# A change to a kernel

A Trainium2 kernel in raw Bass. Each change is traced through the code before it is run; then its result is given, and at the end why.

## The inputs

From the reference program:

~~~python
D_MODEL = 1024
BATCH = 1
SEQ = 512
DEPTH = 2
DEC_BATCH = 1
DEC_SEQ = 64
PAST_LEN = 256
CHUNK = 64
Q_BLOCK = 128
ROPE_THETA = 10000.0
NORM_EPS = 1e-6
NEG_INF = -1e30
A_HEADS = 8
A_D_NOPE = 64
A_D_ROPE = 32
A_D_QK = A_D_NOPE + A_D_ROPE
A_D_V = 64
A_D_CQ = 256
A_D_C = 128
A_COLS = A_D_CQ + A_D_C + A_D_ROPE
B_HEADS = 8
B_HD = 64
B_WIDTH = B_HEADS * B_HD
B_W_LORA = 64
B_A_LORA = 64
B_G_LORA = 128
B_PROJ = 3 * B_WIDTH + B_W_LORA + B_A_LORA + B_G_LORA
B_LN_EPS = 64e-5
C_HEADS = 8
C_KV_HEADS = 2
C_HD = 64
C_IDX_HEADS = 8
C_IDX_D = 64
C_TOPK = 256
C_COLS = C_HEADS * C_HD + 2 * C_KV_HEADS * C_HD + C_IDX_HEADS * C_IDX_D + C_IDX_D + C_IDX_HEADS
D_GROUPS = 4
D_WIDTH = 512
D_SPAN = 128
D_COLS = 2 * D_WIDTH
PEER_HEADS = 8
PEER_N_KEYS = 128
PEER_N_EXPERTS = PEER_N_KEYS * PEER_N_KEYS
PEER_DK = 128
PEER_TOPK = 16
PEER_BLOCK = 128
L0_IN = A_COLS + B_PROJ
L1_IN = C_COLS + D_COLS
L0_OUT_IN = A_HEADS * A_D_V + B_WIDTH
L1_OUT_IN = C_HEADS * C_HD + D_WIDTH
~~~

The reference program's inputs, by name, type and shape:

~~~text
x_prompt: float32 [1, 512, 1024]
x_sample: float32 [1, 64, 1024]
cache_a_ckv: float32 [1, 256, 128]
cache_a_krope: float32 [1, 256, 32]
state_b_wkv: float32 [1, 8, 64, 64]
state_b_shift: float32 [1, 1792]
cache_c_k: float32 [1, 256, 2, 64]
cache_c_v: float32 [1, 256, 2, 64]
cache_c_kidx: float32 [1, 256, 64]
l0_norm_mix: float32 [1024]
l0_w_in: float32 [1024, 2208]
a_q_norm: float32 [256]
a_w_uq: float32 [256, 768]
a_kv_norm: float32 [128]
a_w_ukv: float32 [128, 1024]
a_q_gain: float32 [96]
a_k_gain: float32 [96]
b_mu: float32 [1792]
b_w0: float32 [512]
b_w2: float32 [64, 512]
b_a0: float32 [512]
b_a2: float32 [64, 512]
b_g2: float32 [128, 512]
b_kk: float32 [512]
b_ka: float32 [512]
b_rk: float32 [8, 64]
b_ln_g: float32 [512]
b_ln_b: float32 [512]
l0_w_out: float32 [1024, 1024]
l0_norm_ffn: float32 [1024]
l0_peer_wq: float32 [1024, 1024]
l0_peer_keys: float32 [8, 2, 128, 64]
l0_peer_u: float32 [16384, 1024]
l0_peer_v: float32 [16384, 1024]
l1_norm_mix: float32 [1024]
l1_w_in: float32 [1024, 2376]
c_q_gain: float32 [64]
c_k_gain: float32 [64]
c_kidx_gain: float32 [64]
d_ln_g: float32 [512]
d_ln_b: float32 [512]
d_ws: float32 [4, 128, 128]
d_bs: float32 [4, 128]
l1_w_out: float32 [1024, 1024]
l1_norm_ffn: float32 [1024]
l1_peer_wq: float32 [1024, 1024]
l1_peer_keys: float32 [8, 2, 128, 64]
l1_peer_u: float32 [16384, 1024]
l1_peer_v: float32 [16384, 1024]
~~~

## The kernel

This version passes the check below. Parts that the changes do not touch are left out, as marked.

~~~python
from contextlib import ExitStack
import numpy as np
import concourse.bass as bass
from concourse import mybir
P = 128
F32 = mybir.dt.float32
U32 = mybir.dt.uint32
ALU = mybir.AluOpType
ACT = mybir.ActivationFunctionType
AX = mybir.AxisListType
D = 1024
KD = D // P
SEQ, DEC, PAST = 512, 64, 256
NT = 5
TOK = SEQ + DEC
PADT = NT * P
KT7 = 7
EPS = 1e-6
# ... lines 19 to 21 left out
ACOLS = ACQ + AC + AROPE
BH, BHD, BW = 8, 64, 512
BT = 14
# ... lines 25 to 27 left out
CHK = 64
NCH = TOK // CHK
# ... lines 30 to 32 left out
NK = 128
PH, PK = 8, 16
# ... lines 35 to 37 left out
RING = 8
SLOTS = 16
class Signal:
    def __init__(self, handle):
        self.h, self.base = handle, 0
    def at(self, n):
        return self.base + n
    def end(self, n):
        self.base += n
class Chain:
    def __init__(self, eng, signal, base=0):
        self.eng, self.s, self.base, self.n = eng, signal, base, 0
# ... lines 50 to 56 left out
class Roots:
    half = None
    def __init__(self, sig):
        self.asked, self.done, self.n = sig("roots_asked"), sig("roots_done"), 0
# ... lines 61 to 69 left out
    def give(self, pool, i, ap):
        pool.wait_ge(self.asked.h, self.asked.at(i + 1))
        half = self.half[:, 0:1]
        half = half.broadcast_to(list(ap.shape)) if len(ap.shape) == 2 else half
        pool.tensor_tensor(ap, ap, half, ALU.pow).then_inc(self.done.h, 1)
    def end(self):
        self.asked.end(self.n), self.done.end(self.n)
class Room:
    def __init__(self, flat):
        self.flat, self.at = flat, 0
    def take(self, *shape):
        n = int(np.prod(shape))
        v = self.flat[:, self.at:self.at + n]
        self.at += n
        assert self.at <= self.flat.shape[1]
        if len(shape) == 1:
# ... lines 86 to 91 stand in the diff
    ctx = ExitStack()
    with ctx:
        def sb(stack, name, shape, dt=F32):
            return stack.enter_context(nc.sbuf_tensor(name, shape, dt))
        names = {}
        def sig(name):
            if name not in names:
                names[name] = Signal(ctx.enter_context(nc.semaphore(name)))
            return names[name]
        pairs = [ctx.enter_context(nc.psum_tensor(f"banks{i}", [P, 1024], F32)) for i in range(4)]
        bank = [pairs[i // 2][:, 512 * (i % 2):512 * (i % 2) + 512] for i in range(8)]
        X = sb(ctx, "X", [P, NT, D])
        IDN = sb(ctx, "IDN", [P, 130])
        ident = IDN[:, 0:128]
        Roots.half = IDN[:, 128:129]
        own = sb(ctx, "own", [P, OWN])
        ring = sb(ctx, "ring", [P, RING, 2 * D])
        wide = ring[:, :, :].rearrange("p r n -> p (r n)")
        side = own[:, 0:SIDE]
        done = Room(own[:, SIDE:])
        OC, OBT = done.take(NT, 512), done.take(4, PADT)
        lo = ExitStack()
        CST = sb(lo, "CST", [P, 1408])
        BV = sb(lo, "BV", [P, V_MU + BT])
        MIX = sb(lo, "MIX", [P, BT + 4 + 40])
        dve_chain = sig("dve_chain")
        loaded = sig("loaded")
        stored = sig("stored")
        def attention(tag, rows, QT, key_of, V_of, SEL, scale, OUT, prefetch, zero):
            with ExitStack() as st:
# ... lines 122 to 127 left out
                sc, so, mx, ex, tr, pt, rd, pv, fi = (sig(n) for n in (
# ... lines 129 to 133 left out
                with nc.Block() as block:
# ... lines 135 to 141 left out
                    def _(pe):
# ... lines 143 to 149 left out
                        def turn(u):
                            h, j = units[u]
                            pe.wait_ge(ex.h, ex.at(u + 1))
# ... lines 153 to 157 left out
                            mm.then_inc(tr.h, 1)
# ... lines 159 to 178 left out
                    def _(dve):
                        def soft(u):
# ... lines 181 to 183 left out
                            if u >= 3:
                                dve.wait_ge(ex.h, ex.at(u - 2))
# ... lines 186 to 189 left out
                        def finish(u):
                            h, j = units[u]
                            dve.wait_ge(ex.h, ex.at(u + 1))
# ... lines 193 to 206 left out
                    def _(act):
                        def expo(u):
# ... lines 209 to 211 left out
                            if u >= 3:
                                act.wait_ge(tr.h, tr.at(u - 2))
                                act.wait_ge(rd.h, rd.at(u - 2))
                            act.activation(E[:, s, 0:n], S[:, s, 0:n], ACT.Exp, bias=nmx[:, s, :],
                                           accum_out=den[:, s, :]).then_inc(ex.h, 1)
                        def copy(u):
                            h, j = units[u]
                            n = QT_KEYS[j] * P
                            act.wait_ge(tr.h, tr.at(u + 1))
# ... lines 221 to 232 left out
        PA = sb(l0, "PA", [P, NT, ACOLS])
        PB = sb(l0, "PB", [P, BT, TOK])
        big, by = Room(wide), Room(side)
# ... lines 236 to 239 left out
        PC = sb(l0, "PCe", [P, NCH, 4])
        lw = ExitStack()
        W2A, G2 = sb(lw, "W2A", [P, 2, BW]), sb(lw, "G2", [P, BW])
        zl, ll = sig("lora_zeroed"), sig("lora_loaded")
        def prefetch(sp):
            sp.dma_start(CST[:, :], io["cst"]).then_inc(sig("constants_loaded").h, 16)
            sp.wait_ge(zl.h, zl.at(1))
            for dst, src in ((W2A[0:64, 0, :], io["b_w2"]), (W2A[64:P, 1, :], io["b_a2"]), (G2[:, :], io["b_g2"])):
                sp.dma_start(dst, src).then_inc(ll.h, 16)
        def zero(pool):
            pool.memset(W2A[:, :, :], 0.0).then_inc(zl.h, 1)
        MSK = side[:, V_END:V_END + NT * 512].rearrange("p (t n) -> p t n", t=NT)
# ... lines 252 to 261 stand in the diff
    order += [("b", n) for n in range(3)]
    n = 3
    for t in range(NT):
        order.append(("turn_in", t))
        if t % 2:
            order.append(("b", n))
            n += 1
    order += [("lift", 0), ("b", n), ("lift", 1)]
# ... lines 270 to 282 left out
SLABS = [(0, 3), (3, 2), (5, 2), (7, 1), (8, 2), (10, 2), (12, 1), (13, 1)]
HOMES = [0, 1, 2, 3, 1, 2, 3, 1]
def front(nc, io, sb, sig, st, bank, IDN, BV, MIX, CST, X, PA, PB, SH, OBT, big, by, QT, KT, V):
    stored, dve_chain = sig("stored"), sig("dve_chain")
    ident = IDN[:, 0:128]
    XT = sb(st, "XT", [P, KD, PADT])
# ... lines 289 to 291 left out
    ss, sx = sb(st, "ssA", [P, 2, NT]), sb(st, "ssX", [P, NT])
# ... lines 293 to 311 left out
    gl, ml, border = sig("gains_loaded"), sig("masks_loaded"), sig("borders")
# ... lines 313 to 317 left out
    xl = [sig(f"x_loaded{i}") for i in range(NT)]
    xz, sx_, xm, xr, xn, xt, xc = (sig(n) for n in (
        "x_zeroed", "x_squares", "x_means", "x_roots", "x_normed", "x_turned", "x_copied"))
    mm_, ev = sig("products"), sig("evacuated")
    sq, cn, tr, lat = sig("squares"), sig("normed"), sig("transposed"), sig("latents_copied")
# ... lines 323 to 325 left out
    order = front_order()
# ... lines 327 to 330 left out
    with nc.Block() as block:
        @block.sync
        def _(sp):
            def x_tile(t, s):
                sp.dma_start(X[:, t, :], io["x_prompt"][0, t * P:(t + 1) * P, :]).then_inc(s.h, 16)
            x_tile(0, xl[0])
            sp.dma_start(gain, io["l0_norm_mix"].partition_broadcast(P)).then_inc(xl[0].h, 16)
            sp.dma_start(IDN[:, :], io["idn"]).then_inc(xl[0].h, 16)
            sp.dma_start(BV[:, :], io["bvec"]).then_inc(bv.h, 16)
# ... lines 340 to 343 left out
            sp.dma_start(X[0:DEC, 4, :], io["x_sample"][0]).then_inc(xl[4].h, 16)
# ... lines 345 to 378 left out
        def _(pe):
            for what, i in order:
# ... lines 381 to 399 left out
                elif what == "b":
                    f, half = i // 2, i % 2
                    s = slab_of[f]
                    first = SLABS[s][0]
# ... lines 404 to 446 left out
        def _(act):
# ... lines 448 to 454 left out
            for what, i in order:
# ... lines 456 to 463 left out
                elif what == "a":
# ... lines 465 to 467 left out
                    for j, (a, b) in enumerate(((0, ACQ), (ACQ, ACQ + AC))):
                        if i or j:
                            act.wait_ge(sq.h, sq.at(2 * i + j))
                        act.activation(junk[:, 0:b - a], PA[:, i, a:b], ACT.Square,
                                       accum_out=ss[:, j, i:i + 1]).then_inc(sq.h, 1)
# ... lines 473 to 520 left out
        def _(dve):
# ... lines 522 to 529 left out
            for t in range(NT):
                if t + 1 < NT:
                    x_mean(t + 1)
                dve.wait_ge(xl[t].h, xl[t].at(16 if t else 48))
                dve.wait_ge(xr.h, xr.at(t + 1))
                dve.scalar_tensor_tensor(X[:, t, :], X[:, t, :], sx[:, t:t + 1], gain, ALU.mult,
                                         ALU.mult).then_inc(xn.h, 1)
            dve.wait_ge(bv.h, bv.at(16))
            dve.tensor_scalar(omu, BV[:, V_MU:V_MU + BT], -1.0, 1.0, ALU.mult, ALU.add).then_inc(om.h, 1)
# ... lines 539 to 542 left out
            def shift(f):
# ... lines 544 to 546 left out
                dve.wait_ge(ev.h, ev.at(NT + 2 * f + 2))
# ... lines 548 to 553 left out
                dve.engine_nop().then_inc(sh.h, 1)
            dve.wait_ge(gl.h, gl.at(64))
            dve.wait_ge(sq.h, sq.at(2 * NT))
# ... lines 557 to 563 left out
            def squares(u):
# ... lines 565 to 599 left out
        def _(pool):
            pool.wait_ge(xl[0].h, xl[0].at(48))
            for t in range(NT):
                pool.wait_ge(xm.h, xm.at(t + 1))
                pool.tensor_tensor(sx[:, t:t + 1], sx[:, t:t + 1], IDN[:, 128:129], ALU.pow).then_inc(xr.h, 1)
            for i in range(2):
                roots.give(pool, i, ss[:, i, :])
            for u in range(NU):
                roots.give(pool, 2 + u, hs[:, u % 2, :])
    for i, s in enumerate(wl):
        s.end(16 * HOMES.count(i))
    wa.end(16), gl.end(64), ml.end(16), small.end(48), lifts_in.end(32), border.end(16 + BT), stored.end(192)
    mm_.end(NT + 2 * BT), ev.end(NT + 2 * BT), sq.end(2 * NT), cn.end(2 * NT), tr.end(NT), lat.end(2 * NT)
# ... lines 613 to 618 stand in the diff
def mean_heads(dve, hs, width):
    return dve.tensor_scalar(hs, hs, 1.0 / width, EPS, ALU.mult, ALU.add)
def rotate(dve, ch, y, cs, rc, rs, heads, half, done):
# ... lines 622 to 629 left out
    ins = dve.tensor_tensor(y4[:, :, 1, :], rc[:, :, 1, :], rs[:, :, 1, :], ALU.add)
    if done is None:
        ch(ins)
# ... lines 633 to 639 stand in the diff
    stackI = CST[:, 768:832]
    scanm = CST[:, 832:1408]
    loaded, stored, dve_chain = sig("loaded"), sig("stored"), sig("dve_chain")
    big, by = Room(wide), Room(side)
    AR, KB, VC = big.take(NCH, 4, 2, 64), big.take(NCH, 4, 64), big.take(NCH, 4, 64)
    BB = by.take(NCH, 4, 64)
    MSI, M16, MO, M16L = by.take(2, 64), by.take(64), by.take(64), by.take(64)
    halves = [slice(64 * h, 64 * h + 64) for h in range(2)]
# ... lines 648 to 651 left out
    with ExitStack() as s2:
# ... lines 653 to 673 left out
        stt, stc, d2, sp1, rt, ri, bc, kt = (sig(n) for n in (
# ... lines 675 to 678 left out
        with nc.Block() as block:
# ... lines 680 to 687 left out
            def _(dve):
# ... lines 689 to 702 left out
                dve.wait_ge(rt.h, rt.at(1))
# ... lines 704 to 737 left out
            def _(act):
# ... lines 739 to 776 left out
                for p in range(4):
# ... lines 778 to 789 left out
                    act.activation(PC[:, :, p], T4[:, :, CHK], ACT.Copy).then_inc(pc.h, 1)
# ... lines 791 to 864 left out
        pd.end(4), kn.end(8), tn.end(2), za.end(4), zg.end(12), mh.end(8), zl.end(1), ll.end(48), cl.end(16), pc.end(4)
        stt.end(1), stc.end(1), d2.end(4), sp1.end(4), rt.end(1), ri.end(1), bc.end(4), kt.end(8)
        d1.end(4), e1.end(8), d4.end(4), sp2.end(5), d5.end(5), vm.end(5), vcp.end(5), d6.end(4)
    lw.close()
    with ExitStack() as s2:
        XF = X[:, :, :].rearrange("p t d -> p (t d)")
# ... lines 871 to 876 stand in the diff
                 (PF, 0, cut(PF, 10, 1024)),
                 (PF, 3584, cut(PF, 10, 4608))]
        class Work:
            def __init__(self, lane):
                buf, first, slabs = lanes[lane]
                self.M1 = doubles(buf, first)
                self.M2 = doubles(buf, first + 512)
                (self.Bt, self.Kt, self.Dt, self.Dg, self.O, self.ID, self.D2, self.D2T, self.W1, self.W2) = (
                    x.rearrange("p (q n) -> p q n", q=4) for x in slabs)
                self.D4, self.D4T, self.D8T = self.Dt, self.Dg, self.ID
                self.WT, self.NT = self.D2, self.D2T
                self.YC, self.YQ = self.W1, self.W2
                self.b = bank[2 * lane:2 * lane + 2]
# ... lines 890 to 898 left out
        st_sig, y_sig = sig("state_stored"), sig("y_blocks")
        NS, LAG, PRODUCTS = 18, 6, 17
        last = NCH - 1
# ... lines 902 to 904 left out
        turns = [(tau, c, tau - LAG * c) for tau in range(LAG * last + NS) for c in range(NCH) if 0 <= tau - LAG * c < NS]
# ... lines 906 to 917 left out
        def pe_stage(pe, c, k):
# ... lines 919 to 954 left out
            elif k == 13:
                if c:
                    pe.wait_ge(st_sig.h, st_sig.at(c))
# ... lines 958 to 997 left out
        def dve_stage(dve, ch, c, k):
# ... lines 999 to 1028 left out
            elif k == 15:
                ch(tt(ST[:, :, :], v4(b[1]), ST[:, :, :], ALU.add))
                tt(ST[:, :, :], ST[:, :, :], PC[:, c, :].unsqueeze(2).broadcast_to([P, 4, 64]),
                   ALU.mult).then_inc(st_sig.h, 1)
# ... lines 1033 to 1041 left out
            else:
# ... lines 1043 to 1048 left out
                dve.wait_ge(taken[lane].h, taken[lane].at(2 * count(c, k) + 2))
                o = OBT[:, :, c * 64:c * 64 + 64]
                ch(tt(o, o, w.YQ, ALU.add))
                ch(tt(o, o, G[:, :, c * 64:c * 64 + 64], ALU.mult))
# ... lines 1053 to 1063 stand in the diff
            for b, k in FIRST.get(tau, ()):
                if (b, k) == (0, 0):
                    pe.wait_ge(oc.h, oc.at(1))
# ... lines 1067 to 1077 stand in the diff
            def _(sp):
                wv = io["l0_w_out"].rearrange("(k p) n -> p k n", p=P)
                def through(c):
                    sp.wait_ge(made[c % LANES].h, made[c % LANES].at(count(c, 15) + 1))
# ... lines 1082 to 1089 stand in the diff
                sp.wait_ge(stored.h, stored.at(16))
# ... lines 1091 to 1132 stand in the diff
NG = len(GROUPS)
S_ALL = NG * SLOTS
ENDS = [SLOTS * (1 + max(g for g in range(NG) if GROUPS[g][0] == j)) for j in range(len(PASSES))]
# ... lines 1136 to 1145 left out
class Experts:
    def __init__(self, io, sig, bank, ident, X, XN, QP, KB, ring, take):
        self.io, self.bank, self.ident = io, bank, ident
        self.X, self.XN, self.QP, self.KB, self.ring = X, XN, QP, KB, ring
        self.IOT, self.FOLD = take([PK]), take([DEC])
        self.SC, self.SW = take([2, NK]), take([2, NK])
        self.TS, self.TF = take([2, PK]), take([2, PK])
        self.CA, self.CW = take([PK, PK]), take([PK * PK])
        self.BS, self.BF = take([PK]), take([2, PK])
        self.OH, self.SEL, self.EF = take([2, PK, PK]), take([2, PK]), take([PK])
        self.NM, self.GX, self.GS, self.GT = take([1]), take([PK]), take([2]), take([3, PK])
        self.HD, self.HG, self.WG = take([2, SLOTS]), take([2, SLOTS]), take([2, SLOTS])
        self.DG = take([4, P])
        self.TI, self.BP, self.BQ, self.EI = take([2, PK], U32), take([PK], U32), take([2, PK], U32), take([2, PK], U32)
        self.scored, self.copied, self.searched, self.best, self.exped, self.experts = (sig(n) for n in (
            "key_scores", "key_scores_copied", "key_scores_searched", "best_known", "gate_exps", "experts_known"))
        self.gates, self.dots, self.gelus, self.weights, self.diagonals = (sig(n) for n in (
            "gates_known", "u_dots", "gelus", "weights_known", "diagonals"))
        self.v_tensor, self.v_vector, self.summed = sig("v_on_tensor"), sig("v_on_vector"), sig("sums_added")
        self.OUT, self.taken = take([2, 512]), sig("sums_taken")
        self.steps = sig("route_steps")
        self.gathered = [sig(f"gathered{i}") for i in range(RING)]
    def pe_route(self, pe, g):
        j, h = GROUPS[g]
        t = PASSES[j][1]
        if g >= 1:
            pe.wait_ge(self.copied.h, g)
        out = self.bank[0][:, 0:2 * NK]
        if t == 4:
            for odd in range(2):
# ... lines 1176 to 1182 stand in the diff
        if g >= 1:
            act.wait_ge(self.searched.h, g)
        act.activation(self.SC.rearrange("p a n -> p (a n)"), self.bank[0][:, 0:2 * NK],
                       ACT.Copy).then_inc(self.copied.h, 1)
    def act_exp(self, act, g):
        act.wait_ge(self.best.h, g + 1)
        act.activation(self.GX, self.BS, ACT.Exp, bias=self.NM, accum_out=self.GS[:, 0:1]).then_inc(self.exped.h, 1)
# ... lines 1190 to 1277 left out
    def dve_dot(self, dve, s):
# ... lines 1279 to 1283 left out
        dve.scalar_tensor_tensor(u, u, 1.0, self.XN[:, of_slot(s)[1], :], ALU.mult, ALU.mult,
                                 accum_out=self.HD[:, g % 2, k:k + 1]).then_inc(self.dots.h, 1)
# ... lines 1286 to 1298 left out
        for half in range(2):
# ... lines 1300 to 1305 left out
        for half in range(2):
# ... lines 1307 to 1316 left out
        for half in range(2):
# ... lines 1318 to 1331 left out
        on, cols = (self.FOLD, DEC) if of_slot(s)[1] == 4 else (self.ident, P)
# ... lines 1333 to 1341 left out
    def pe_weigh(self, pe, s):
# ... lines 1343 to 1347 left out
        first, final = (next(i for i in order if not on_vector(i)) for order in (tile, reversed(tile)))
# ... lines 1349 to 1351 left out
        for half in range(2):
# ... lines 1353 to 1356 left out
class Banks:
    def __init__(self, sig, bank, first):
        self.tile = {first + i: bank[first + i] for i in range(8 - first)}
        self.written = {b: sig(f"bank{b}_written") for b in self.tile}
        self.emptied = {b: sig(f"bank{b}_emptied") for b in self.tile}
        self.taken = {b: 0 for b in self.tile}
# ... lines 1363 to 1385 left out
        self.io, self.banks, self.ident, self.X, self.XN, self.QP, self.ex = io, banks, ident, X, XN, QP, experts
        self.tiles, self.before, self.nt = tiles, before, len(tiles)
# ... lines 1388 to 1392 left out
        big = max(self.n)
        at = [0]
# ... lines 1395 to 1400 left out
        self.PC = cut(own, nt * CCOLS, [nt, CCOLS])
# ... lines 1402 to 1405 left out
        at[0] = 3 * (CCOLS + 2 * DW)
        self.W = [cut(own, 2048, [2048]) for _ in range(2)]
        self.GM = cut(own, D, [D])
        self.IW, self.hs, self.ms, self.ss = cut(own, 24, [3, 8]), cut(own, 33, [3, 11]), cut(own, 6, [3, 2]), cut(own, 6, [2, 3])
# ... lines 1410 to 1421 left out
        xn = XN[:, f0:f0 + 2, :].rearrange("p t n -> p (t n)")
# ... lines 1423 to 1531 left out
        for name, turns in (("pe", pe), ("act", act), ("dve", dve), ("pool", pool)):
            turns.sort(key=lambda x: x[0])
            self.todo[name] = [(base + scale * x[0], *x[1:]) for x in turns]
        self.end = self.todo["act"][-1][0]
# ... lines 1536 to 1538 left out
        self.at = {}
# ... lines 1540 to 1561 left out
        io, nt, b = self.io, self.nt, self.banks
# ... lines 1563 to 1577 left out
        for half in range(2):
# ... lines 1579 to 1619 left out
        b, ident, nt = self.banks, self.ident, self.nt
# ... lines 1621 to 1796 left out
        half = lambda ap: self.half.broadcast_to(list(ap.shape))
# ... lines 1798 to 1974 left out
class Layer0:
    def __init__(self, io, sig, banks, ident, X, XN, QP, experts, side, late, OC, OBT, plan):
        self.io, self.banks, self.ident, self.X, self.XN, self.QP, self.ex = io, banks, ident, X, XN, QP, experts
        self.OC, self.OBT, self.before = OC, OBT, None
        room = Room(side)
        self.W = [room.take(HK, 512) for _ in range(2)]
        self.GM, self.ss = room.take(D), room.take(NT)
        self.XQ = Room(late).take(KD, 512)
        counts = dict(squares=4, means=4, roots=4, normed=4, slab0=16 * (NO + NQ) // 2, slab1=16 * (NO + NQ) // 2,
                      half_slabs=(NO + NQ) // 2, x_doubled=16, queries_zeroed=1)
        def span(name):
            s = sig("mixer_" + name)
            mark = Signal(s.h)
            mark.base = s.base
            s.end(counts[name])
            return mark
        self.sq, self.mn, self.rt, self.xn, self.sl0, self.sl1, self.hs_, self.xd, self.qz = (span(n) for n in counts)
        self.plan(**plan)
# ... lines 1993 to 2020 left out
        for name, turns in (("pe", pe), ("act", act), ("dve", dve), ("pool", pool)):
# ... lines 2022 to 2025 left out
        self.at = {}
# ... lines 2027 to 2055 left out
    def pe(self, pe, kind, *key):
        b, ident = self.banks, self.ident
# ... lines 2058 to 2074 left out
        elif kind == "turn":
            i, half = key
            pe.wait_ge(self.xn.h, self.xn.at(i + 1))
# ... lines 2078 to 2093 left out
    def act(self, act, kind, *key):
# ... lines 2095 to 2100 left out
        elif kind == "square":
# ... lines 2102 to 2104 left out
            act.activation(self.XN[:, REST[i], :], self.X[:, REST[i], :], ACT.Square,
                           accum_out=self.ss[:, i:i + 1]).then_inc(self.sq.h, 1)
# ... lines 2107 to 2122 left out
    def pool(self, pool, kind, i):
        pool.wait_ge(self.mn.h, self.mn.at(i + 1))
        x = self.ss[:, i:i + 1]
        pool.tensor_tensor(x, x, self.half, ALU.pow).then_inc(self.rt.h, 1)
    def dve(self, dve, ch, kind, *key):
# ... lines 2128 to 2134 left out
        elif kind == "mean":
            i, = key
            dve.wait_ge(self.sq.h, self.sq.at(i + 1))
            x = self.ss[:, i:i + 1]
            dve.tensor_scalar(x, x, 1.0 / D, EPS, ALU.mult, ALU.add).then_inc(self.mn.h, 1)
        elif kind == "scale":
            i, = key
            dve.wait_ge(self.rt.h, self.rt.at(i + 1))
            dve.scalar_tensor_tensor(self.XN[:, REST[i], :], self.X[:, REST[i], :], self.ss[:, i:i + 1], self.GM,
                                     ALU.mult, ALU.mult).then_inc(self.xn.h, 1)
        else:
            b.get(dve, self.at["out", 1, 3])
            dve.memset(self.QP[:, 4, :, :], 0.0).then_inc(self.qz.h, 1)
class Beside:
    def __init__(self, mixers, name):
        self.turns = [(m, x) for m in mixers for x in m.todo[name]]
        self.n = 0
    def until(self, now):
        while self.n < len(self.turns) and self.turns[self.n][1][0] <= now:
# ... lines 2154 to 2160 stand in the diff
    KB = sb(st, "KY", [P, PH + 1, 2 * NK])
    keep = sb(st, "keep", [P, 2048 + 512 + 4 + NT * 64 + 3 * CHD])
    flat = own[:, :]
# ... lines 2164 to 2173 stand in the diff
    KT = k0[:, 0:1024].rearrange("p (a n) -> p a n", a=2)
    IKT = k0[:, 1024:1536]
    VV = k0[:, 1536:2048].rearrange("p (k a n) -> p k a n", k=4, a=2)
    WT = k0[:, 2048:2560].rearrange("p (g n) -> p g n", g=4)
    DB = k0[:, 2560:2564]
    RT = k0[:, 2564:2884].rearrange("p (t n) -> p t n", t=NT)
    gn = k0[:, 2884:3076].rearrange("p (g n) -> p g n", g=3)
    named = [0]
    def take(shape, dt=F32):
        named[0] += 1
# ... lines 2184 to 2189 stand in the diff
    mixers = [rest]
    for tiles, base, plan in ((SETS[0], 324, PLAN_A), (SETS[1], 580, PLAN_B)):
        mixers.append(Layer1(io, sig, banks, ident, X, XN, QP, ex, flat, keeps, tiles, base, plan, mixers[-1]))
    one, two = mixers[1:]
    for m in mixers:
        m.half, m.going = half, {}
# ... lines 2196 to 2210 stand in the diff
                for i in range(2):
                    q, n = slice(64 * i, 64 * i + 64), slice(NK * i, NK * i + NK)
                    sp.dma_start(KB[q, 0:PH, n], kv[:, i].rearrange("h d n -> d h n")).then_inc(kl.h, 16)
# ... lines 2214 to 2220 stand in the diff
            for dst, src in ((WT, io["dws_t"]), (DB, io["dbs_t"]), (RT, io["rope_c"]),
                             (gn[:, 0, :], io["c_q_gain"].partition_broadcast(P)),
# ... lines 2223 to 2228 stand in the diff
            keys(1)
            two.sp(sp)
            for j, (layer, t) in enumerate(PASSES):
                if layer:
                    sp.wait_ge(ex.summed.h, 2 * (j + 1))
                    if t == 4:
                        sp.dma_start(io["out_y_s"][0], X[0:DEC, 4, :]).then_inc(stored.h, 16)
                    else:
                        sp.dma_start(io["out_y_p"][0, t * P:(t + 1) * P, :], X[:, t, :]).then_inc(stored.h, 16)
            sp.wait_ge(stored.h, stored.at(16 * NT))
            for m in (one, two):
                m.sp_wait(sp)
        @block.gpsimd
        def _(pool):
# ... lines 2243 to 2254 stand in the diff
                if s == 3:
                    pool.wait_ge(ol.h, ol.at(160))
                    pool.affine_select(out=WT, in_=WT, compare_op=ALU.is_ge, fill=0.0, base=0,
                                       pattern=[[0, 4], [1, P]], channel_multiplier=-1).then_inc(wm.h, 1)
                for m, x in beside.until(s - RING + PRE):
# ... lines 2260 to 2286 stand in the diff
                    pe.wait_ge(wm.h, wm.at(1))
                if s:
                    ex.pe_weigh(pe, s - 1)
                g, k = (s - 1) // SLOTS, (s - 1) % SLOTS
                if s == 5:
                    ex.pe_route(pe, 2)
                if s and k == 10 and g + 3 < NG:
# ... lines 2294 to 2296 left out
                    if h == 0 and j in q_pass:
                        q_pass[j].finished(pe)
                        banks.spent(pe, q_pass[j].at["query", 1, 3])
                        if q_pass[j] is one:
                            pe.wait_ge(kl.h, kl.at(128))
                    ex.pe_route(pe, g + 3)
                for m, x in beside.until(s):
# ... lines 2304 to 2322 stand in the diff
                if s in ENDS:
                    ex.act_take(act, ENDS.index(s))
                if s % 2:
                    ex.act_pair(act, s - 1)
                if s == 3:
                    ex.act_exp(act, 1)
# ... lines 2329 to 2338 left out
        def _(dve):
            ch = Chain(dve, ex.steps)
            chm = Chain(dve, sig("mixer_steps"))
            dve.tensor_tensor(ex.FOLD, ident[:, 0:DEC], ident[:, DEC:P], ALU.add).then_inc(fo.h, 1)
# ... lines 2343 to 2361 stand in the diff
            dve.wait_ge(ol.h, ol.at(160))
            beside = Beside(mixers, "dve")
            for s in range(S_ALL + 3):
                g, k = s // SLOTS, s % SLOTS
                if s < S_ALL:
                    if s in doubled:
                        dve.wait_ge(doubled[s].xd.h, doubled[s].xd.at(16))
# ... lines 2369 to 2402 left out
def _constants():
# ... lines 2404 to 2423 left out
    own = np.concatenate([np.arange(SEQ), PAST + np.arange(P)])
# ... lines 2425 to 2446 left out
    arrays, io = {}, {}
# ... lines 2448 to 2450 left out
        io[name] = nc.dram_tensor(f"in_{name}", v.shape, mybir.dt.from_np(v.dtype), kind="ExternalInput").ap()
# ... lines 2452 to 2464 left out
~~~

## The check

Each version is built for the chip and then run in the instruction-level simulator with its race detector on. The run must end, and the outputs must be finite and agree with the reference within bounds. A version can fail by a data race, a semaphore race, a deadlock, NaN or inf, wrong values, a read of memory that it has not written, or a refusal by the build. The simulator fills memory that was never written with NaN and refuses most reads of bytes that still belong to an earlier tile.

## Change 1, to the kernel above

~~~diff
--- before.py
+++ after.py
@@ -86,6 +86,13 @@
             return v
         names = "abcd"[:len(shape)]
         return v.rearrange(f"p ({' '.join(names)}) -> p {' '.join(names)}", **dict(zip(names[1:], shape[1:])))
+class FirstTile:
+    def __init__(self, side):
+        room = Room(side[:, 2624:])
+        self.XT, self.QP = room.take(KD, P), room.take(2, P)
+        room = Room(side[:, 4096:])
+        self.GM, self.ss = room.take(D), room.take(NT)[:, 4:5]
+        self.XN, self.KB = room.take(D), room.take(2, 2 * NK)
 OWN = 3 * (CCOLS + 2 * DW) + 4096 + D + 83
 SIDE = OWN - 2 * NT * 512
 def encoder(nc, io):
@@ -252,10 +259,11 @@
         attention("A", AQK, QT, lambda a, h, c, n: KT[0:AQK, h, c:c + n], lambda a, h, k: V[:, k, h, :],
                   MSK, float(AQK) ** -0.5, OC,
                   prefetch, zero)
-        rwkv(nc, io, sb, sig, bank, CST, BV, MIX, PC, lw, W2A, G2, IDN, wide, side, PA, PB, OC, OBT, X)
+        first = FirstTile(side)
+        rwkv(nc, io, sb, sig, bank, CST, BV, MIX, PC, lw, W2A, G2, IDN, wide, side, PA, PB, OC, OBT, X, first)
         l0.close()
         lo.close()
-        tail(nc, io, sb, sig, bank, ident, IDN[:, 128:129], X, own, ring, OC, OBT)
+        tail(nc, io, sb, sig, bank, ident, IDN[:, 128:129], X, own, ring, OC, OBT, first)
 V_END = KT7 * AH * AV
 def front_order():
     order = [("x", 0), ("x", 1), ("a", 0), ("x", 2), ("a", 1), ("x", 3), ("a", 2), ("x", 4), ("a", 3), ("a", 4)]
@@ -613,6 +621,7 @@
     roots.end()
     up.end(NU), cp.end(NU), ro.end(NU), t2.end(NU), e2.end(2 * NU)
     bv.end(16), om.end(1), sh.end(BT)
+    sx_.end(NT), xm.end(NT), xr.end(NT), xn.end(NT), xt.end(2 * NT), xc.end(2 * NT)
 def square_heads(dve, ch, y, sq, hs):
     ch(dve.tensor_tensor(sq, y, y, ALU.mult))
     ch(dve.tensor_reduce(hs, sq, AX.X, ALU.add))
@@ -633,7 +642,7 @@
     else:
         ins.then_inc(done.h, 1)
 V_W0, V_A0, V_KK, V_KA, V_RK, V_LG, V_LB, V_MU = 0, 4, 8, 12, 16, 20, 24, 28
-def rwkv(nc, io, sb, sig, bank, CST, BV, MIX, PC, lw, W2A, G2, IDN, wide, side, PA, PB, OC, OBT, X):
+def rwkv(nc, io, sb, sig, bank, CST, BV, MIX, PC, lw, W2A, G2, IDN, wide, side, PA, PB, OC, OBT, X, first):
     ident, eps = IDN[:, 0:128], IDN[:, 129:130]
     onesbd, maskSI, mask16, maskO, mask16L = (
         CST[:, 0:128], CST[:, 128:384], CST[:, 384:512], CST[:, 512:640], CST[:, 640:768])
@@ -871,6 +880,7 @@
         PF = PB[:, :, :].rearrange("p f n -> p (f n)")
         FO = sb(s2, "first_weights", [P, 7, D])
         first_out = [FO[:, k, :] for k in range(7)] + [wide[:, big.at + 256:big.at + 256 + D]]
+        first_end = big.at + 256 + D
         cut = lambda buf, n, first=0: [buf[:, first + 256 * i:first + 256 * i + 256] for i in range(n)]
         doubles = lambda buf, first: buf[:, first:first + 512].rearrange("p (q a n) -> p q a n", q=4, a=2)
         lanes = [(XF, 2560, cut(XF, 6, 3584) + cut(AF, 4)),
@@ -1053,11 +1063,17 @@
                 return
             ins.then_inc(taken[lane].h, parts)
         ot, oc, fo, xf = (sig(n) for n in ("heads_turned", "heads_copied", "first_out", "first_x_loaded"))
-        OCT = XF[:, 3584:4096]
-        FIRST = {56: [(0, 0), (0, 1)], 57: [(0, 2), (0, 3)], 58: [(1, 0), (1, 1)], 59: [(1, 2), (1, 3)],
-                 60: [(0, 4), (0, 5)], 61: [(0, 6), (1, 4)], 62: [(1, 5), (1, 6)], 63: [(0, 7)], 64: [(1, 7)]}
+        ad, sq, mn, rt, xn, tr, xt, qm, ev = (sig(n) for n in (
+            "added", "x_squares", "x_means", "x_roots", "x_normed", "x_turned", "x_copied", "lifted", "lifted_copied"))
+        early = Room(wide[:, first_end:])
+        OCT, X0, WQ2 = early.take(512), early.take(D), early.take(KD, 2 * P)
+        XT0, GM, ss0, XN0, QP2, KB2 = first.XT, first.GM, first.ss, first.XN, first.QP, first.KB
+        first.X = X0
+        order = [(b, k) for b in range(2) for k in range(8)]
+        FIRST = {46 + i: order[i:i + 1] for i in range(8)} | {54 + i: order[8 + 2 * i:10 + 2 * i] for i in range(4)}
+        youngest = {tau: c for tau, c, k in turns}
         def first_tile(pe, tau):
-            if tau == 54:
+            if tau == 44:
                 for k in range(4):
                     m = pe.transpose(bank[6][:, k * P:(k + 1) * P], OC[:, 0, k * P:(k + 1) * P], ident)
                 m.then_inc(ot.h, 1)
@@ -1067,11 +1083,57 @@
                     pe.wait_ge(wl[0].h, wl[0].at(16))
                 if (b, k) == (0, 4):
                     pe.wait_ge(wl[1].h, wl[1].at(32))
+                    pe.wait_ge(ob.h, ob.at(2))
                 lhs = OCT[:, k * P:(k + 1) * P] if k < 4 else OBT[:, k - 4, 0:P]
                 m = pe.matmul(bank[7 - b], lhs, first_out[k][:, b * 512:(b + 1) * 512], start=(k == 0), stop=(k == 7))
                 if k == 7:
                     m.then_inc(fo.h, 1)
-        zs = sig("state_zeroed")
+            if tau == 61:
+                pe.wait_ge(xn.h, xn.at(1))
+                for b in range(2):
+                    for k in range(4):
+                        m = pe.transpose(bank[6 + b][:, k * P:(k + 1) * P], XN0[:, (4 * b + k) * P:(4 * b + k + 1) * P], ident)
+                    m.then_inc(tr.h, 1)
+            if tau in (63, 64):
+                h = tau - 63
+                if h == 0:
+                    pe.wait_ge(xt.h, xt.at(2))
+                    pe.wait_ge(gl.h, gl.at(32))
+                for k in range(KD):
+                    m = pe.matmul(bank[6 + h][:, 0:P], WQ2[:, k, h * P:h * P + P], XT0[:, k, :],
+                                  start=(k == 0), stop=(k == KD - 1))
+                m.then_inc(qm.h, 1)
+        def first_tile_act(act, tau):
+            if tau == 45:
+                act.wait_ge(ot.h, ot.at(1))
+                act.activation(OCT, bank[6], ACT.Copy).then_inc(oc.h, 1)
+            elif tau == 58:
+                act.wait_ge(ad.h, ad.at(2))
+                act.activation(XN0, X0, ACT.Square, accum_out=ss0).then_inc(sq.h, 1)
+            elif tau == 62:
+                for b in range(2):
+                    act.wait_ge(tr.h, tr.at(1 + b))
+                    act.activation(XT0[:, 4 * b:4 * b + 4, :], bank[6 + b].rearrange("p (k n) -> p k n", k=4),
+                                   ACT.Copy).then_inc(xt.h, 1)
+            elif tau in (64, 65):
+                h = tau - 64
+                act.wait_ge(qm.h, qm.at(h + 1))
+                act.activation(QP2[:, h, :], bank[6 + h][:, 0:P], ACT.Copy).then_inc(ev.h, 1)
+        def first_tile_dve(dve, tau):
+            if tau in (54, 58):
+                b = (tau - 54) // 4
+                q = slice(b * 512, (b + 1) * 512)
+                dve.wait_ge(xf.h, xf.at(16))
+                dve.wait_ge(fo.h, fo.at(b + 1))
+                dve.tensor_tensor(X0[:, q], bank[7 - b], X0[:, q], ALU.add).then_inc(ad.h, 1)
+            elif tau == 59:
+                dve.wait_ge(sq.h, sq.at(1))
+                dve.tensor_scalar(ss0, ss0, 1.0 / D, EPS, ALU.mult, ALU.add).then_inc(mn.h, 1)
+            elif tau == 60:
+                dve.wait_ge(gl.h, gl.at(32))
+                dve.wait_ge(rt.h, rt.at(1))
+                dve.scalar_tensor_tensor(XN0, X0, ss0, GM, ALU.mult, ALU.mult).then_inc(xn.h, 1)
+        zs, ob, gl = sig("state_zeroed"), sig("first_heads_done"), sig("gains_loaded")
         wl = [sig(f"weights_loaded{i}") for i in range(2)]
         with nc.Block() as block:
             @block.sync
@@ -1082,8 +1144,14 @@
                 sp.dma_start(FO[:, 0:4, :], wv[:, 0:4, :]).then_inc(wl[0].h, 16)
                 sp.dma_start(FO[:, 4:7, :], wv[:, 4:7, :]).then_inc(wl[1].h, 16)
                 sp.dma_start(first_out[7], wv[:, 7, :]).then_inc(wl[1].h, 16)
-                through(6)
-                sp.dma_start(XF[:, 2560:3584], io["x_prompt"][0, 0:P, :]).then_inc(xf.h, 16)
+                wqv = io["l0_peer_wq"].rearrange("(k p) n -> p k n", p=P)
+                sp.dma_start(X0, io["x_prompt"][0, 0:P, :]).then_inc(xf.h, 16)
+                sp.dma_start(GM, io["l0_norm_ffn"].partition_broadcast(P)).then_inc(gl.h, 16)
+                sp.dma_start(WQ2, wqv[:, :, 0:2 * P]).then_inc(gl.h, 16)
+                sp.wait_ge(zs.h, zs.at(3))
+                for i in range(2):
+                    q, n = slice(64 * i, 64 * i + 64), slice(NK * i, NK * i + NK)
+                    sp.dma_start(KB2[q, :, n], io["keys_t0"][0:2, i].rearrange("h d n -> d h n")).then_inc(gl.h, 16)
                 sp.wait_ge(st_sig.h, st_sig.at(last))
                 sp.dma_start(io["out_b_wkv_p"], ST[:, :, :]).then_inc(stored.h, 16)
                 through(last - 1)
@@ -1091,42 +1159,52 @@
                 sp.dma_start(ST[:, :, :], io["wkv_t"]).then_inc(loaded.h, 16)
                 sp.wait_ge(st_sig.h, st_sig.at(NCH))
                 sp.dma_start(io["out_b_wkv_s"], ST[:, :, :]).then_inc(stored.h, 16)
+                sp.wait_ge(gl.h, gl.at(64))
                 sp.wait_ge(stored.h, stored.at(32))
             @block.tensor
             def _(pe):
                 for tau, c, k in turns:
-                    if c == last:
+                    if c == youngest[tau]:
                         first_tile(pe, tau)
                     pe_stage(pe, c, k)
             @block.scalar
             def _(act):
                 for tau, c, k in turns:
                     act_stage(act, c, k)
-                    if (tau, c) == (55, last):
-                        act.wait_ge(ot.h, ot.at(1))
-                        act.activation(OCT, bank[6], ACT.Copy).then_inc(oc.h, 1)
+                    if c == youngest[tau]:
+                        first_tile_act(act, tau)
             @block.gpsimd
             def _(pool):
                 pool.memset(ST[:, :, :], 0.0).then_inc(zs.h, 1)
                 pool.memset(OBT[:, :, TOK:PADT], 0.0).then_inc(zs.h, 1)
+                pool.memset(KB2, 0.0).then_inc(zs.h, 1)
                 for c in range(NCH):
+                    if c == last:
+                        pool.wait_ge(mn.h, mn.at(1))
+                        pool.tensor_tensor(ss0, ss0, IDN[:, 128:129], ALU.pow).then_inc(rt.h, 1)
                     roots.give(pool, c, ys[:, 1, :])
             @block.vector
             def _(dve):
                 ch = Chain(dve, dve_chain)
                 for tau, c, k in turns:
                     if (c, k) == (0, 15):
-                        dve.wait_ge(zs.h, zs.at(2))
+                        dve.wait_ge(zs.h, zs.at(3))
                     if (c, k) == (last, 15):
                         dve.wait_ge(loaded.h, loaded.at(16))
                     dve_stage(dve, ch, c, k)
+                    if (c, k) in ((0, 17), (1, 17)):
+                        dve.wait_ge(dve_chain.h, dve_chain.at(ch.n))
+                        dve.engine_nop().then_inc(ob.h, 1)
+                    if c == youngest[tau]:
+                        first_tile_dve(dve, tau)
                 dve_chain.end(ch.n)
+        ob.end(2), gl.end(64), ad.end(2), sq.end(1), mn.end(1), rt.end(1), xn.end(1), tr.end(2), xt.end(2), qm.end(2), ev.end(2)
         roots.end()
         for lane in range(LANES):
             n = len(range(lane, NCH, LANES)) * PRODUCTS
             made[lane].end(n), taken[lane].end(2 * n)
         y_sig.end(NCH)
-        loaded.end(16), stored.end(32), zs.end(2), st_sig.end(NCH)
+        loaded.end(16), stored.end(32), zs.end(3), st_sig.end(NCH)
 SETS = ((0, 1, 4), (2, 3))
 PASSES = [(layer, t) for layer in range(2) for half in SETS for t in half]
 GROUPS = [(j, h) for j, (layer, t) in enumerate(PASSES) for h in range(4 if t == 4 else PH)]
@@ -1176,7 +1254,8 @@
                 m = pe.matmul(out, self.QP[:, 4, 2 * h + odd, :], self.KB[:, 2 * h + odd, :],
                               start=(odd == 0), stop=(odd == 1))
         else:
-            m = pe.matmul(out, self.QP[:, t, h, :], self.KB[:, h, :], start=True, stop=True)
+            q, k = (self.first.QP, self.first.KB) if g < 2 else (self.QP[:, t, :, :], self.KB)
+            m = pe.matmul(out, q[:, h, :], k[:, h, :], start=True, stop=True)
         m.then_inc(self.scored.h, 1)
     def act_copy(self, act, g):
         act.wait_ge(self.scored.h, g + 1)
@@ -2154,7 +2233,7 @@
             m, x = self.turns[self.n]
             self.n += 1
             yield m, x[1:]
-def tail(nc, io, sb, sig, bank, ident, half, X, own, ring, OC, OBT):
+def tail(nc, io, sb, sig, bank, ident, half, X, own, ring, OC, OBT, first):
     st = ExitStack()
     XN = sb(st, "XN", [P, NT, D])
     QP = sb(st, "QP", [P, NT, PH, P])
@@ -2164,10 +2243,8 @@
     whole = Room(ring[:, :, :].rearrange("p r n -> p (r n)"))
     whole.take(KD, D)
     WQ = whole.take(KD, D)
-    wq, gl = [sig(f"weights_loaded{i}") for i in (2, 3)], sig("gains_loaded")
-    xl, tr, mm_, ad, sq, mn, rt, xn, xt, qm, ev = (sig(n) for n in (
-        "first_x_loaded", "transposed", "first_out", "added", "squares", "roots_asked", "roots_done", "normed",
-        "evacuated", "lifted", "lifted_copied"))
+    wq = [sig(f"weights_loaded{i}") for i in (2, 3)]
+    qm, ev, xd, nd = (sig(n) for n in ("lifted", "lifted_copied", "first_x_copied", "first_normed_copied"))
     kz, kl, fo, wm, ol = sig("keys_zeroed"), sig("keys_loaded"), sig("fold_ready"), sig("mix_masked"), sig("others_loaded")
     stored, xz = sig("outputs_stored"), sig("x_zeroed")
     k0 = keep[:, :]
@@ -2184,6 +2261,7 @@
         v = sb(st, f"route{named[0]}", [P] + shape, dt)
         return v[tuple(slice(None) for _ in range(len(shape) + 1))]
     ex = Experts(io, sig, bank, ident, X, XN, QP, KB, ring, take)
+    ex.first = first
     banks = Banks(sig, bank, 3)
     rest = Layer0(io, sig, banks, ident, X, XN, QP, ex, flat[:, 0:SIDE], flat[:, SIDE:], OC, OBT, PLAN_0)
     keeps = (KT, IKT, VV, WT, DB, RT, gn)
@@ -2196,15 +2274,12 @@
     q_pass = {PASSES.index((1, SETS[0][0])): one, PASSES.index((1, SETS[1][0])): two}
     doubled = {ENDS[PASSES.index((i, 4)) - 1]: m for i, m in ((0, rest), (1, one))}
     PRE = 3
-    x_first = X[:, :, :].rearrange("p t d -> p (t d)")[:, 2560:3584]
-    XT0 = XN[:, 4, :].rearrange("p (k n) -> p k n", k=KD)
-    ss0 = rest.ss[:, 4:5]
     with nc.Block() as block:
         @block.sync
         def _(sp):
-            sp.dma_start(rest.GM, io["l0_norm_ffn"].partition_broadcast(P)).then_inc(gl.h, 16)
             wqv = io["l0_peer_wq"].rearrange("(k p) n -> p k n", p=P)
-            sp.dma_start(WQ[:, :, 0:512], wqv[:, :, 0:512]).then_inc(wq[0].h, 16)
+            sp.wait_ge(xd.h, xd.at(1))
+            sp.dma_start(WQ[:, :, 2 * P:512], wqv[:, :, 2 * P:512]).then_inc(wq[0].h, 16)
             sp.wait_ge(kz.h, kz.at(1))
             def keys(layer):
                 kv = io[f"keys_t{layer}"]
@@ -2214,7 +2289,6 @@
                     sp.dma_start(KB[q, PH, n], kv[0, i]).then_inc(kl.h, 16)
             keys(0)
             sp.dma_start(WQ[:, :, 512:], wqv[:, :, 512:]).then_inc(wq[1].h, 16)
-            sp.wait_ge(ad.h, ad.at(2))
             for t in range(1, 4):
                 sp.dma_start(X[:, t, :], io["x_prompt"][0, t * P:(t + 1) * P, :]).then_inc(ol.h, 16)
             sp.dma_start(X[0:DEC, 4, :], io["x_sample"][0]).then_inc(ol.h, 16)
@@ -2223,6 +2297,8 @@
                              (gn[:, 1, :], io["c_k_gain"].partition_broadcast(P)),
                              (gn[:, 2, :], io["c_kidx_gain"].partition_broadcast(P))):
                 sp.dma_start(dst, src).then_inc(ol.h, 16)
+            sp.wait_ge(qm.h, qm.at(PH - 2))
+            sp.wait_ge(ex.scored.h, 2)
             rest.sp(sp)
             one.sp(sp)
             sp.wait_ge(ex.scored.h, NG // 2)
@@ -2243,12 +2319,10 @@
             pool.memset(KB[:, :, :], 0.0).then_inc(kz.h, 1)
             pool.iota(ex.IOT, [[1, PK]], base=0, channel_multiplier=0,
                       allow_small_or_imprecise_dtypes=True).then_inc(kz.h, 1)
-            pool.wait_ge(mn.h, mn.at(1))
-            pool.tensor_tensor(ss0, ss0, half, ALU.pow).then_inc(rt.h, 1)
             beside = Beside(mixers, "pool")
             for s in range(S_ALL):
                 if s == RING // 2:
-                    pool.wait_ge(qm.h, qm.at(PH))
+                    pool.wait_ge(qm.h, qm.at(PH - 2))
                 ex.pool_gather(pool, s)
                 if s - RING in ENDS:
                     ex.pool_sum(pool, ENDS.index(s - RING))
@@ -2260,27 +2334,20 @@
                     m.pool(pool, *x)
         @block.tensor
         def _(pe):
-            pe.wait_ge(xn.h, xn.at(1))
-            for b in range(2):
-                for k in range(4):
-                    m = pe.transpose(bank[6 + b][:, k * P:(k + 1) * P], XN[:, 0, (4 * b + k) * P:(4 * b + k + 1) * P], ident)
-                m.then_inc(tr.h, 1)
-            pe.wait_ge(xt.h, xt.at(2))
-            for h in range(PH):
-                if h % 4 == 0:
+            ex.pe_route(pe, 0)
+            ex.pe_route(pe, 1)
+            pe.wait_ge(kl.h, kl.at(64))
+            for i in range(PH - 2):
+                h = i + 2
+                if h in (2, 4):
                     pe.wait_ge(wq[h // 4].h, wq[h // 4].at(16))
-                if h >= 4:
-                    pe.wait_ge(ev.h, ev.at(h - 3))
+                if i >= 4:
+                    pe.wait_ge(ev.h, ev.at(i - 3))
                 for k in range(KD):
-                    m = pe.matmul(bank[3 + h % 4][:, 0:P], WQ[:, k, h * P:h * P + P], XT0[:, k, :],
+                    m = pe.matmul(bank[3 + i % 4][:, 0:P], WQ[:, k, h * P:h * P + P], first.XT[:, k, :],
                                   start=(k == 0), stop=(k == KD - 1))
                 m.then_inc(qm.h, 1)
-                if h in (1, 2):
-                    if h == 1:
-                        pe.wait_ge(kl.h, kl.at(64))
-                    pe.wait_ge(ev.h, ev.at(h))
-                    ex.pe_route(pe, h - 1)
-            pe.wait_ge(ev.h, ev.at(PH))
+            pe.wait_ge(ev.h, ev.at(PH - 2))
             beside = Beside(mixers, "pe")
             for s in range(S_ALL + 1):
                 if s == 2:
@@ -2304,19 +2371,13 @@
                     m.pe(pe, *x)
         @block.scalar
         def _(act):
-            act.wait_ge(ad.h, ad.at(2))
-            act.activation(XN[:, 0, :], X[:, 0, :], ACT.Square, accum_out=ss0).then_inc(sq.h, 1)
-            for b in range(2):
-                act.wait_ge(tr.h, tr.at(1 + b))
-                act.activation(XT0[:, 4 * b:4 * b + 4, :], bank[6 + b][:, :].rearrange("p (k n) -> p k n", k=4),
-                               ACT.Copy).then_inc(xt.h, 1)
-            for h in range(PH):
-                act.wait_ge(qm.h, qm.at(h + 1))
-                act.activation(QP[:, 0, h, :], bank[3 + h % 4][:, 0:P], ACT.Copy).then_inc(ev.h, 1)
-                if h == 1:
-                    ex.act_copy(act, 0)
+            ex.act_copy(act, 0)
+            act.activation(X[:, 0, :], first.X, ACT.Copy).then_inc(xd.h, 1)
             ex.act_exp(act, 0)
             ex.act_copy(act, 1)
+            for i in range(PH - 2):
+                act.wait_ge(qm.h, qm.at(i + 1))
+                act.activation(QP[:, 0, i + 2, :], bank[3 + i % 4][:, 0:P], ACT.Copy).then_inc(ev.h, 1)
             beside = Beside(mixers, "act")
             for s in range(S_ALL):
                 g, k = s // SLOTS, s % SLOTS
@@ -2343,19 +2404,12 @@
             dve.memset(X[DEC:P, 4, :], 0.0).then_inc(xz.h, 1)
             dve.wait_ge(fo.h, fo.at(1))
             dve.wait_ge(xz.h, xz.at(1))
-            dve.wait_ge(xl.h, xl.at(16))
-            for b in range(2):
-                dve.wait_ge(mm_.h, mm_.at(b + 1))
-                q = slice(b * 512, (b + 1) * 512)
-                dve.tensor_tensor(X[:, 0, q], bank[7 - b], x_first[:, q], ALU.add).then_inc(ad.h, 1)
-            dve.wait_ge(sq.h, sq.at(1))
-            dve.tensor_scalar(ss0, ss0, 1.0 / D, EPS, ALU.mult, ALU.add).then_inc(mn.h, 1)
-            dve.wait_ge(gl.h, gl.at(16))
-            dve.wait_ge(rt.h, rt.at(1))
-            dve.scalar_tensor_tensor(XN[:, 0, :], X[:, 0, :], ss0, rest.GM, ALU.mult, ALU.mult).then_inc(xn.h, 1)
             dve.wait_ge(kz.h, kz.at(2))
             for _ in ex.dve_route(dve, ch, 0):
                 pass
+            dve.tensor_copy(XN[:, 0, :], first.XN).then_inc(nd.h, 1)
+            dve.wait_ge(nd.h, nd.at(1))
+            dve.wait_ge(xd.h, xd.at(1))
             route = ex.dve_route(dve, ch, 1)
             for _ in range(6):
                 next(route)
~~~

### Trace

1. The diff, in order.
 - `FirstTile`: views on `side` for XT, QP, GM, ss, XN, KB.
 - `encoder`, `rwkv`, `tail`: pass `first`.
 - `front`: ends six x_* semaphores.
 - `rwkv` memory: `first_end`; OCT, X0 and WQ2 placed in `wide`.
 - `first_tile` runs earlier and gains transposes and two head lifts on banks 6 and 7. New ACT and DVE hooks; new semaphores ad, sq, mn, rt, xn, tr, xt, qm, ev, ob, gl.
 - sync queue: loads X0, GM, WQ2, KB2. pool: zeroes KB2, one more root.
 - `pe_route`: groups 0 and 1 read `first.QP` and `first.KB`.
 - `tail`: drops the first-tile work, lifts six heads, copies X0 and XN0.

2. Does `FirstTile` fit and stay clear? CCOLS = 512+256+512+64+8 = 1352, so OWN = 3·2376+4096+1024+83 = 12331 and SIDE = 7211. XT is 2624..3648 and QP 3648..3904. GM is 4096..5120, ss 5120..5125, XN 5125..6149, KB 6149..6661. In `rwkv`, `by` takes 2304+128+3·64 = 2624, exactly where XT begins. With HK = 4, `rest.GM` falls at 4096, the same bytes as `first.GM`, which explains the removed tail load. Lines 648 to 651 are left out. The printed takes are disjoint.

3. `wide` has 8·2048 = 16384 columns. The printed `big` takes come to 4608+2304+2304 = 9216, giving `first_end` 10496 and an end for OCT, X0, WQ2 at 14080. `Room.take` asserts the bound. In the tail WQ covers 8192..16384, over X0. The load there follows `sp.wait_ge(xd.h, xd.at(1))`, signalled by ACT's copy of X0. WQ2's last readers are in the previous block. Gathers into slot 4 and up wait for `qm.at(PH - 2)`, which follows the WQ loads. Closed.

4. Schedule. `turns` runs tau 0..65; `youngest[tau]` is the largest c, for example 7 at 44 and 8 at 65. PE transposes into bank 6 at 44, ACT copies at 45, matmuls into bank 7 run at 46..53 and into bank 6 at 54..57. DVE adds bank 7 after fo ≥ 1 and bank 6 after fo ≥ 2. The three printed lanes take banks 0..5, so 6 and 7 are apart. The transposes at 61 follow xn, hence ad ≥ 2 and both bank reads. Lift 0 on bank 6 waits for xt ≥ 2; lift 1 is on bank 7. No bank collision appears.

5. Can the new pool wait stall a cycle? Pool waits for `mn.at(1)` before `give(8)`. DVE raises mn at tau 59, after chunk 7's last stage (42+17 = 59), so `give(7)` can finish beforehand. DVE then waits for rt at 60. Chunk 8's output stages come near tau 64, after that. ACT's hook 58 waits for DVE's hook 58, which waits for PE's 57. All arrows point backwards in tau. No deadlock.

6. OBT: k ≥ 4 waits `ob.at(2)`. Each ob increment follows `dve.wait_ge(dve_chain.h, dve_chain.at(ch.n))` after chunks 0 and 1 at k = 17, that is tau 17 and 23, well before 50. The columns read, 0:128, are those two chunks.

7. DVE's same-engine read-after-write on X0 is covered: its writes raise ad, ACT waits for ad ≥ 2 and raises sq, and DVE waits for sq at 59. ss0 passes DVE, pool, DVE through mn and rt. Closed by those waits.

8. What does `gl` promise? Base is 64 after front. Four DMAs on the sync queue increment it by 16: `GM`, then `WQ2`, then, after `sp.wait_ge(zs.h, zs.at(3))`, two `KB2` loads. DVE at tau 60 and PE at 63 wait only for `gl.at(32)`. The question is whether 32 can be met without GM and WQ2. The gate on the KB2 loads is three pool memsets, which finish at the block's beginning and depend on neither load. So all four can be in flight together.

9. The Trainium skill's DMA page says completion is not FIFO per issuing engine, and that two in-flight DMAs sharing a semaphore let a later one's increments fill the count. Here WQ2 is 128 × 2048 floats, 1 MiB, while each KB2 load is 64 partitions of 2×128 floats, 64 KiB. GM's 16 plus one KB2's 16 add up to 32, and two KB2 loads' also do, so early increments of the KB2 loads can fill the count while WQ2 is still landing. Does another wait cover the reader? DVE's other wait there is `rt.at(1)`, and it concerns neither WQ2 nor GM. The queue waits for `gl.at(64)` only at its end, after the readers. In practice tau 60 is late, but lateness is not an order. The partial wait stays open.

10. Contrast with other waits: `wl[1].at(32)`, `xl[0].at(48)`, `ol.at(160)` take the full count of their DMAs, and `kl.at(64)` precedes the second layer's loads, which are issued after a wait on `ex.scored`. The 32-of-64 wait on gl is unlike these.

11. Tail. QP[:, 0, 0:2] is no longer written, but groups 0 and 1 use `first.QP`. `rest.sp`, which may overwrite XT and QP at 2624..3904, follows `qm.at(PH - 2)` and `ex.scored` ≥ 2. ACT's order is copy 0, X copy, exp 0, copy 1, then evacuations. PE stalls at `ev` only from i = 4, after both routes, so it moves. DVE waits nd and xd before going on. qm and ev bases advance by 2 in `rwkv`, matching two increments each.

12. New `front` ends: NT for squares, means, roots, normed; 2·NT for turned and copied. The turning lines are left out; five tiles in two halves agree with ten.

13. Weighing: memory, banks, ordering by tau and the tail hold on the printed lines. The one open fault is `gl.at(32)`, which increments from different unordered DMAs can meet, on every build. A data race on GM is the same fault seen from the bytes. The forecast is a failure reported as a semaphore race.

Verdict before the run: it fails with a semaphore race (chance of passing: 14 in 100).

### Result

The version failed with a semaphore race.

~~~text
SemaphoreRace: DVE (I-5832) waits for semaphore $108 gains_loaded >= 96, which can be met by SP (I-2952) (incremented it to 80), SP (I-2953) (incremented it to 96) and also by SP (I-2955) (incremented it to 112), SP (I-2956) (incremented it to 128): on hardware the wait may pass after either.
~~~

## Trying a fix

Steps 8 and 9 found it. `gains_loaded` has base 64: `gl.at(32)` is 96, SP's I-2952 and I-2953 (`GM`, `WQ2`) give 80 and 96, and I-2955 and I-2956 (`KB2`) give 112 and 128. The `KB2` loads must follow the first two completions.

~~~diff
--- before.py
+++ after.py
@@ -1150,4 +1150,5 @@
                 sp.dma_start(WQ2, wqv[:, :, 0:2 * P]).then_inc(gl.h, 16)
                 sp.wait_ge(zs.h, zs.at(3))
+                sp.wait_ge(gl.h, gl.at(32))
                 for i in range(2):
                     q, n = slice(64 * i, 64 * i + 64), slice(NK * i, NK * i + NK)
~~~

The sync queue now issues the `KB2` loads only once `GM` and `WQ2` have brought the count to 96, so their increments come after those that DVE at 60 and PE at 63 count. Neither counted load depends on a later queue entry, so no cycle arises, and the total stays 64. What remains is a second fault hidden behind this one, perhaps in left-out lines; the printed memory and bank orders look closed. Chance of passing: 84 in 100.

The patched version passed the check.

The run confirms that the added wait closes the semaphore race, and the check reports no other fault; the patched version was not run on a chip. The patch cures the fault: every `KB2` increment now follows those of `GM` and `WQ2`. It gives up the overlap of the `KB2` loads with those two, and holds back the sync queue's later entries. Raising both readers' waits to `gl.at(64)` is another place to mend it.

## Why change 1 failed

The deciding rule is the message's: a wait for a count must not be met by increments other than those it relies on, unless these are ordered after the wait or after the increments that it counted. Before the change the tail kept to it. `gl` counted only the gain load and DVE waited for its full 16, while the `WQ` and key loads had semaphores of their own.

A chip is exposed too. The Trainium skill's DMA page says that completion is not FIFO per issuing engine, and reports stale data on trn2 when in-flight DMAs shared a semaphore. No run shown tells whether these loads would still be landing at tau 60 on a chip.

The trace in hindsight. The forecast before the first run was right. Step 8 decided it, by showing that the `KB2` gate depends on neither earlier load; step 9 supplied the completion rule.

Step 1's "new semaphores" are new only to `rwkv`: apart from `ob`, each takes a name that `front` or `tail` already used, and `gains_loaded` brings its base of 64 from `front`.

Step 9's "after the readers" is not borne out for PE's lift at 64. The wait follows `st_sig.at(NCH)`, raised by DVE in chunk 8's stage 15, at tau 63. DVE's read at tau 60 does come before it, but no printed line orders PE's lift at 64 before it.

Step 5's "All arrows point backwards in tau" is false for the arrow it names just before: ACT's hook 58 waits for DVE's hook at the same tau. That arrow closes no cycle, since DVE waits for `sq` only at 59.

Step 2's "With HK = 4" rests on a left-out value, and step 12 on left-out turning lines. The patched version keeps the memory layout, banks and tail order, which met no complaint in the simulator.

To carry over. When loads that share one semaphore are moved or added, count every DMA that can be in flight when a reader waits, and check that the wait asks for all their increments, or that the increments it leaves uncounted are ordered after the wait itself or after the increments that it counts, since issue order on one queue does not tell which loads have landed.
